# A change to a kernel

A Trainium2 kernel in Tile. Each change is traced through the code before it is run; then its result is given, and at the end why.

## The inputs

From the reference program:

~~~python
D_MODEL = 1024
BATCH = 1
SEQ = 1024
DEPTH = 1
N_MIXERS = 2
N_HYENA_LAYERS = (DEPTH + N_MIXERS - 1) // N_MIXERS
N_NA_LAYERS = DEPTH // N_MIXERS
GRID_W = 64
RMS_EPS = 1e-6
HY_SHORT_CONV = 3
HY_EMB_DIM = 33
HY_N_BANDS = (HY_EMB_DIM - 1) // 2
HY_FILTER_WIDTH = 64
HY_FAST_DECAY_PCT = 0.3
HY_SLOW_DECAY_PCT = 1.5
HY_DECAY_TARGET = 1e-2
NA_HEADS = 16
NA_HEAD_DIM = D_MODEL // NA_HEADS
NA_KH = 8
NA_KW = 16
FFN_HIDDEN = -(-8 * D_MODEL // (3 * 256)) * 256
kernel_name = "hybrid_hyena_natten_encoder"
_drawn_inputs = setup_inputs
def setup_inputs(seed: int = 0) -> dict:
    key = jax.random.key(seed)
    ks = iter(jax.random.split(key, 40))
    nrm = lambda shape, scale: scale * jax.random.normal(next(ks), shape, jnp.float32)
    D, F, NH, NN = D_MODEL, FFN_HIDDEN, N_HYENA_LAYERS, N_NA_LAYERS
    base_decay = jnp.abs(jnp.linspace(math.log(HY_DECAY_TARGET) / HY_SLOW_DECAY_PCT,
                                      math.log(HY_DECAY_TARGET) / HY_FAST_DECAY_PCT, D, dtype=jnp.float32))
    return {
        "x": nrm((BATCH, SEQ, D), 1.0),
        "norm_mix": 1.0 + nrm((DEPTH, D), 0.02),
        "norm_ffn": 1.0 + nrm((DEPTH, D), 0.02),
        "norm_final": 1.0 + nrm((D,), 0.02),
        "hy_w_in": nrm((NH, D, 3 * D), D ** -0.5),
        "hy_b_in": nrm((NH, 3 * D), 0.02),
        "hy_conv_w": nrm((NH, HY_SHORT_CONV, 3 * D), HY_SHORT_CONV ** -0.5),
        "hy_conv_b": nrm((NH, 3 * D), 0.02),
        "hy_f_w1": nrm((NH, HY_EMB_DIM, HY_FILTER_WIDTH), HY_EMB_DIM ** -0.5),
        "hy_f_b1": nrm((NH, HY_FILTER_WIDTH), 0.02),
        "hy_f_w2": nrm((NH, HY_FILTER_WIDTH, HY_FILTER_WIDTH), HY_FILTER_WIDTH ** -0.5),
        "hy_f_b2": nrm((NH, HY_FILTER_WIDTH), 0.02),
        "hy_f_w3": nrm((NH, HY_FILTER_WIDTH, HY_FILTER_WIDTH), HY_FILTER_WIDTH ** -0.5),
        "hy_f_b3": nrm((NH, HY_FILTER_WIDTH), 0.02),
        "hy_f_freq": 1.0 + nrm((NH, HY_FILTER_WIDTH), 0.02),
        "hy_f_wout": nrm((NH, HY_FILTER_WIDTH, 2 * D), HY_FILTER_WIDTH ** -0.5),
        "hy_decay": base_decay * (1.0 + nrm((NH, 2, D), 0.05)),
        "hy_skip": nrm((NH, D), 0.5),
        "hy_w_out": nrm((NH, D, D), D ** -0.5),
        "hy_b_out": nrm((NH, D), 0.02),
        "na_w_qkv": nrm((NN, D, 3 * D), D ** -0.5),
        "na_b_qkv": nrm((NN, 3 * D), 0.02),
        "na_rpb": nrm((NN, NA_HEADS, 2 * NA_KH - 1, 2 * NA_KW - 1), 0.02),
        "na_w_o": nrm((NN, D, D), D ** -0.5),
        "na_b_o": nrm((NN, D), 0.02),
        "ffn_w_gate": nrm((DEPTH, D, F), D ** -0.5),
        "ffn_w_up": nrm((DEPTH, D, F), D ** -0.5),
        "ffn_w_down": nrm((DEPTH, F, D), F ** -0.5),
    }
def setup_inputs(seed=0):
    import zlib
    import numpy as np
    out = dict(_drawn_inputs(seed))
    spreads = {}
    factors = {'norm_mix': 3.148,
     'norm_ffn': 12.898,
     'norm_final': 8.961,
     'hy_b_in': 3.52,
     'hy_conv_b': 3.364,
     'hy_f_b1': 8.0,
     'hy_f_b2': 8.0,
     'hy_f_b3': 8.0,
     'hy_f_freq': 8.0,
     'hy_decay': 3.354,
     'hy_b_out': 22.552}
    for name, (base, spread) in spreads.items():
        noise = np.random.default_rng([zlib.crc32(name.encode()), seed]).standard_normal(out[name].shape)
        drawn = base * np.exp(spread * noise) if base else spread * noise
        out[name] = __import__('jax').numpy.asarray(drawn.astype(out[name].dtype))
    for name, factor in factors.items():
        out[name] = (out[name] * factor).astype(out[name].dtype)
    return out
~~~

## The kernel

This version passes the check below. Parts that the changes do not touch are left out, as marked.

~~~python
from contextlib import ExitStack
import numpy as np
import concourse.bass as bass
import concourse.tile as tile
from concourse import mybir
from concourse.masks import make_identity
from concourse._compat import with_exitstack
F32 = mybir.dt.float32
F32R = mybir.dt.float32r
AF = mybir.ActivationFunctionType
ALU = mybir.AluOpType
AX = mybir.AxisListType
D = 1024
L = 1024
F = 2816
P = 128
NB = 8
TCKW = dict(schedule_with_timeline_sim=True)
POS = (0, 1, 3, 6, 4, 5, 7, 2)
KAPPA = float(np.sqrt(0.5))
EPS = 1e-6
MAGIC = 12582912.0
INV2PI = float(np.float32(1.0 / (2.0 * np.pi)))
PI_IN = float(np.nextafter(np.float32(np.pi), np.float32(0)))
# ... lines 25 to 35 left out
    inv = np.stack([ct, -st], axis=1).astype(np.float32)
# ... lines 37 to 55 left out
def packed(inputs, const):
    def diag2(w):
        n, c = w.shape
        o = np.zeros((2 * n, 2 * c), np.float32)
        o[:n, :c] = w
        o[n:, c:] = w
        return o
    def columns(v, n):
        return np.asarray(v).reshape(n, P).T
# ... lines 65 to 70 left out
    vec = [np.tile(np.asarray(inputs[k]).reshape(64), 2)[:, None] for k in
# ... lines 72 to 89 left out
def hyena_ffn_kernel(ctx: ExitStack, tc: tile.TileContext, a: dict, out: bass.AP):
    nc = tc.nc
    V, S, G, T = nc.vector, nc.scalar, nc.gpsimd, nc.tensor
    xv = a["x"][0].rearrange("(m j) d -> m j d", j=NB)
    ov = out[0].rearrange("(m j) d -> m j d", j=NB)
    TERMS = ((0, 0), (0, 1), (1, 0))
    sb = ctx.enter_context(tc.tile_pool(name="sb", bufs=1))
    ps = ctx.enter_context(tc.tile_pool(name="ps", bufs=2, space=bass.MemoryType.PSUM))
    def mm_psum(name):
        return ps.tile([P, 1024], F32, tag="mm", name=name)
    def cv_psum(name):
        return ps.tile([P, 1024], F32, tag="cv", name=name)
    def slot(tag, name, shape=(1024,), dt=F32):
        return sb.tile([P, *shape], dt, tag=tag, name=name)
    def small(name, *shape, tag=None, bufs=1, dt=F32):
        return sb.tile([P, *shape], dt, tag=tag or name, name=name, bufs=bufs)
    def load(dst, src):
        return nc.sync.dma_start(dst, src).ins
    def split(hi, lo, src, eng=None):
        S.copy(hi, src)
        (eng or V).tensor_tensor(lo, src, hi.bitcast(F32), ALU.subtract)
    u2 = [
        [slot(f"u{part}{th}", f"u{part}{th}", (NB, 512), F32R) for th in range(2)]
        for part in "hl"
    ]
    def gemm(pt, w, k, first, last, halves=(0, 1)):
        for ti, (wi, ui) in enumerate(TERMS):
            for h in halves:
                T.matmul(
                    pt[:, h * 512 : (h + 1) * 512],
                    w[wi],
                    u2[ui][h][:, k, :],
                    start=first and ti == 0,
                    stop=last and ti == len(TERMS) - 1,
                )
    def low_dma(hi, lo, src):
        S.activation(lo, hi.bitcast(F32), AF.Copy, scale=-1.0)
        G.dma_start(lo.bitcast(F32), src, accum_op=ALU.add)
    def split_dma(hi, lo, src):
        S.copy(hi, src)
        low_dma(hi, lo, src)
    def split_y(i, src, eng=None):
        for th in range(2):
            split(u2[0][th][:, i, :], u2[1][th][:, i, :], src[:, th * 512 : (th + 1) * 512], eng)
    ident = small("ident", P)
    make_identity(nc, ident)
    ones = small("ones", 1)
    V.memset(ones, 1.0)
    epst = small("epst", 1)
    turn = small("turn", 1)
    V.memset(epst, EPS)
    warm = small("warm", 1)
    S.sqrt(warm, ones)
    def rstd_of(ss, n, nm):
        w = small(nm, 32, tag=f"rs{n}", bufs=2)
        rt, r0, q = (w[:, i * n : (i + 1) * n] for i in range(3))
        S.activation(rt, ss, AF.Sqrt, bias=epst)
        V.reciprocal(r0, rt)
        V.scalar_tensor_tensor(q, ss, EPS, r0, ALU.add, ALU.mult)
        V.scalar_tensor_tensor(q, q, -0.5, r0, ALU.mult, ALU.mult)
        V.scalar_tensor_tensor(r0, q, 1.5, r0, ALU.add, ALU.mult)
        return r0
    w_raw, w_hl = {}, {}
    w_count = [0]
    def w_load(n, tag="wt"):
        wt = slot(tag, f"wt{n}", (NB, P))
        load(wt, a["hy_w_in"][0][:, n * P : (n + 1) * P].rearrange("(k p) c -> p k c", p=P))
        w_raw[n] = wt
    def w_high(n, tag=None):
        whl = slot(tag or f"whl{w_count[0] % 2}", f"whl{n}", (2, NB, P), F32R)
        w_count[0] += 1
        S.copy(whl[:, 0], w_raw[n])
        w_hl[n] = whl[:, 0], whl[:, 1]
    def w_low(n):
        low_dma(*w_hl[n], w_raw.pop(n))
    def w_split(n):
        w_high(n)
        w_low(n)
    z_psum = {}
    def project(n, ks, halves=(0, 1)):
        if n not in z_psum:
            z_psum[n] = mm_psum(f"z{n}")
        for k in ks:
            gemm(z_psum[n], [x[:, k, :] for x in w_hl[n]], k, k == 0, k == NB - 1, halves)
# ... lines 174 to 218 left out
    def idle_products(n):
        for _ in range(n):
            T.transpose(idle[:, 0:P], ident, ident)
    def spread_weight():
        pt = cv_psum("gain")
        for h in range(2):
            c = slice(h * 512, (h + 1) * 512)
            T.matmul(pt[:, c], rows[0:1, 1, 0:P], rows[0:1, 0, c], start=True, stop=True)
            V.tensor_scalar(gmix[:, c], pt[:, c], 1.0, None, ALU.mult)
    xns, tps = {}, {}
    def square(j):
        S.activation(
            slot("sT", f"jk{j}"), xs[j], AF.Square, scale=1.0 / 32.0, accum_out=sums[:, j : j + 1]
        )
    rs = {}
    def rstd(j, n=1):
        r = rstd_of(sums[:, j : j + n], n, f"ra{j}")
        for q in range(n):
            rs[j + q] = r[:, q : q + 1]
    def scaled(j):
        xn = xns[j] = slot(("s0", "s1", "xz", "vz")[j % 4], f"xn{j}")
        V.scalar_tensor_tensor(xn, xs[j], rs[j], gmix, ALU.mult, ALU.mult)
    def turn_in(j):
        pt = (mm_psum if j in (0, 2) else cv_psum)(f"tp{j}")
        for k in range(NB):
            T.transpose(pt[:, k * P : (k + 1) * P], xns[j][:, k * P : (k + 1) * P], ident)
        tps[j] = pt.rearrange("p (k m) -> p k m", k=NB)
    def u_of(part, j):
        return u2[part][j // 4][:, :, j % 4 * P : (j % 4 + 1) * P]
    def u_high(j):
        S.copy(u_of(0, j), tps[j])
    def u_low(j):
        V.tensor_tensor(u_of(1, j), tps[j], u_of(0, j).bitcast(F32), ALU.subtract)
    def conv_params():
        bi, cw = cols[:, 0:24], [cols[:, 24 + 24 * i : 48 + 24 * i] for i in range(3)]
        V.tensor_tensor(beta, cw[0], cw[1], ALU.add)
        V.tensor_tensor(beta, beta, cw[2], ALU.add)
        V.tensor_tensor(beta, beta, bi, ALU.mult)
        V.tensor_tensor(beta, beta, cols[:, 96:120], ALU.add)
        V.scalar_tensor_tensor(edge[:, :, 0], cw[0], -1.0, bi, ALU.mult, ALU.mult)
        V.scalar_tensor_tensor(edge[:, :, 1], cw[2], -1.0, bi, ALU.mult, ALU.mult)
    mlp_psum = {}
    def half(t, li):
        return t[:, li // 2, li % 2 * 512 : (li % 2 + 1) * 512]
    def mlp_mm(li):
        pm = mlp_psum[li] = cv_psum(f"pmlp{li}")
        T.matmul(
            pm[:, 0:512],
            (w1, w2, w3)[li],
            feat if li == 0 else half(hnn, li - 1),
            start=True,
            stop=True,
        )
    def mlp_turns(li):
        ar = half(ark, li)
        V.tensor_scalar(ar, mlp_psum[li][:, 0:512], cols2[:, li + 1 : li + 2], turn, ALU.add, ALU.mult)
    def mlp_sin(li):
        ar, kq = half(ark, li), half(ark, 3)
        V.tensor_scalar(kq, ar, MAGIC, None, ALU.add)
        V.scalar_tensor_tensor(ar, kq, MAGIC, ar, ALU.subtract, ALU.subtract)
        S.activation(half(hnn, li), ar, AF.Sin, scale=-2.0 * PI_IN)
    def both_mm():
        pm = mlp_psum[3] = cv_psum("pboth")
        for h in range(2):
            T.matmul(pm[:, h * 512 : (h + 1) * 512], both[:, h], half(hnn, 2), start=True, stop=True)
    def hs_parts():
        for h in range(2):
            c = slice(h * 512, (h + 1) * 512)
            pm = mlp_psum[3][:, c]
            S.copy(hs[:, c], pm)
            V.tensor_tensor(hs[64:128, c], pm[64:128], hs[64:128, c].bitcast(F32), ALU.subtract)
    def piece(n, lo, hi, ti):
        if n not in z_psum:
            z_psum[n] = mm_psum(f"z{n}")
# ... lines 293 to 302 left out
    yd = ctx.enter_context(tc.tile_pool(name="yd", bufs=1, space=bass.MemoryType.DRAM))
    xb = yd.tile([P, NB, 1024], F32, tag="xb", name="xb")
    ydram = [yd.tile([P, 1024], F32, tag=f"yd{i}", name=f"yd{i}") for i in range(NB - 2)]
    def weights_of(n):
        return (cols[:, 24 + 24 * i + n : 25 + 24 * i + n] for i in range(3))
    def conv_base(z, n):
        _, w1_, _ = weights_of(n)
        S.activation(z, z_psum[n], AF.Identity, bias=beta[:, n : n + 1], scale=w1_)
    def conv_rest(z, n):
        w0, _, w2_ = weights_of(n)
        pt = z_psum.pop(n)
        for o, i, w in (
            (z[:, 128:1024], pt[:, 0:896], w0),
            (z[:, 0:896], pt[:, 128:1024], w2_),
            (z[:, 1:128], pt[:, 896:1023], w0),
            (z[:, 896:1023], pt[:, 1:128], w2_),
        ):
            V.scalar_tensor_tensor(o, i, w, o, ALU.mult, ALU.add)
        V.tensor_tensor(z[:, 0:1024:1023], z[:, 0:1024:1023], edge[:, n, :], ALU.add)
    tap_bufs = []
    n_tap = [0]
    def tap_buf():
        if not tap_bufs:
            two = slot("gg0", "taps", (2, 1024))
            tap_bufs.extend([two[:, 0], two[:, 1], slot("ct_g", "tap2")])
        n_tap[0] += 1
        return tap_bufs[(n_tap[0] - 1) % 3]
    second = {}
    def conv_dma(z, n, between=None):
        w0, _, w2_ = weights_of(n)
        pt = z_psum.pop(n)
        ta, tb = tap_buf(), tap_buf()
# ... lines 335 to 337 left out
        G.dma_start(z, ta, accum_op=ALU.add)
# ... lines 339 to 344 left out
    def second_tap(n):
        z, tb = second.pop(n)
        G.dma_start(z, tb, accum_op=ALU.add)
    def ab_tiles(tag, nm):
        ab = slot(tag, nm + "ab", (2, 2, 4, P))
        return ab[:, 0], ab[:, 1]
    def butterfly(av, bv, o, nm, packed=False):
# ... lines 352 to 355 left out
        of = o.rearrange("p r q c -> p (r q) c")
# ... lines 357 to 360 left out
        uu, vv = ct[:, 4:6], ct[:, 6:8]
# ... lines 362 to 381 left out
        for q, kap in ((1, KAPPA), (5, -KAPPA)):
            V.scalar_tensor_tensor(
                o[:, :, q : q + 2], bv[:, :, 0:2], kap, av[:, :, 0:2], ALU.mult, ALU.add
            )
    def run(steps, n=None):
        for x in steps:
            if x == n:
                return
    def first_level(pt, av, bv, r):
        ar, br = (t[:, r].rearrange("p j c -> p (j c)") for t in (av, bv))
        S.copy(br, pt[:, 512:1024])
        V.tensor_tensor(ar, pt[:, 0:512], br, ALU.add)
        V.tensor_tensor(br, pt[:, 0:512], br, ALU.subtract)
    F_, Z_ = {}, {}
    class Filter:
        def __init__(f, i):
            f.i = i
            c = slice(i * P, (i + 1) * P)
            f.fw = small(f"fw{i}", 2, P, tag="fw")
            f.dc = small(f"dc{i}", 2, P, tag="dc", bufs=2)
            src = a["hy_f_wout"][0].rearrange("k (h d) -> k h d", h=2)[:, :, c]
            load(f.fw[0:64], src)
            load(f.fw[64:128], src)
            load(f.dc, a["hy_decay"][0][:, c].partition_broadcast(P))
            F_[i] = f
        def ready(f):
            i = f.i
            f.fwh = small(f"fwh{i}", 2, P, tag="fwh", bufs=2, dt=F32R)
            f.fwl = small(f"fwl{i}", 2, P, tag="fwl", bufs=2, dt=F32R)
            S.copy(f.fwh, f.fw)
            S.activation(f.dc, f.dc, AF.Abs)
            f.hw = slot("hw", f"hw{i}", (NB, 2, P))
        def window(f, j):
            S.activation(f.hw[:, j], f.dc, AF.Exp, scale=negt[:, j : j + 1])
        def low(f):
            V.tensor_tensor(f.fwl, f.fw, f.fwh.bitcast(F32), ALU.subtract)
        def windows(f):
            f.ready()
            f.low()
            for j in range(NB):
                f.window(j)
        def taps_mm(f):
            f.ph = []
            for hf in range(2):
                pt = cv_psum(f"ph{f.i}_{hf}")
                for jj in range(4):
                    j = 4 * hf + jj
                    o = pt[:, jj * 256 : (jj + 1) * 256]
                    js = slice(j * P, (j + 1) * P)
                    T.matmul(o, hs[:, js], f.fwh, start=True, stop=False)
                    T.matmul(o, hs[:, js], f.fwl, start=False, stop=True)
                f.ph.append(pt)
        def taps(f):
            for hf in range(2):
                hv = f.hw[:, 4 * hf : 4 * hf + 4].rearrange("p j h c -> p (j h c)")
                V.tensor_tensor(hv, f.ph[hf], hv, ALU.mult)
            V.memset(f.hw[0:1, 0, 1, :], 0.0)
        def spectrum_mm(f):
            f.pg = []
            for r in range(2):
                pt = cv_psum(f"pg{f.i}_{r}")
                for j in range(NB):
                    jj = (NB - j) % NB
                    o = pt[:, j * P : (j + 1) * P]
                    T.matmul(o, fwd[r][:, j, :], f.hw[:, j, 0, :], start=True, stop=False)
                    T.matmul(o, fwd[2 * r][:, jj, :], f.hw[:, jj, 1, :], start=False, stop=True)
                f.pg.append(pt)
        def first(f, r):
            if r == 0:
                f.av, f.bv = ab_tiles("ab_g", f"g{f.i}")
            first_level(f.pg[r], f.av, f.bv, r)
        def butterfly(f):
            f.gg = slot("gg1", f"gg{f.i}", (2, NB, P))
            return butterfly(f.av, f.bv, f.gg, f"g{f.i}")
        def absolute(f):
            f.hv = f.hw.rearrange("p j h c -> p (j h c)")
            S.activation(f.hv, f.hv, AF.Abs)
        def norm(f):
            f.l1 = l1s[:, f.i % 2]
            for n in (1024, 512, 256):
                V.tensor_tensor(f.hv[:, 0:n], f.hv[:, 0:n], f.hv[:, n : 2 * n], ALU.add)
            V.tensor_tensor(f.l1, f.hv[:, 0:128], f.hv[:, 128:256], ALU.add)
# ... lines 464 to 467 left out
    def x1_base(b):
        z = blocks[b]
        z.xz = slot("xz", f"xz{b}")
        conv_base(z.xz, 8 + b)
    def x1_rest(b):
        conv_rest(blocks[b].xz, 8 + b)
    def v_conv(b, between=None):
        z = blocks[b]
        z.vz = slot("vz", f"vz{b}")
        conv_base(z.vz, 16 + b)
        conv_dma(z.vz, 16 + b, between)
    def x0_conv(b, last=False):
        z = blocks[b]
        z.x0 = slot("vz" if last else "x0", f"x0{b}")
        conv_base(z.x0, b)
        if last:
            conv_rest(z.x0, b)
        else:
            conv_dma(z.x0, b)
    def signal(b):
        z = blocks[b]
        z.s = slot(f"s{b % 2}", f"sig{b}")
        V.tensor_tensor(z.s, z.vz, z.xz, ALU.mult)
    def turn_signal(b):
        z = blocks[b]
        z.pst = cv_psum(f"pst{b}")
        for j in range(NB):
            T.transpose(z.pst[:, j * P : (j + 1) * P], z.s[:, j * P : (j + 1) * P], ident)
    def turned_signal(b):
        z = blocks[b]
        z.sT = slot("sT", f"sT{b}", (NB, P))
        S.copy(z.sT.rearrange("p j c -> p (j c)"), z.pst)
    def forward_mm(b):
        z = blocks[b]
        z.pp = []
        for r in range(2):
            pt = cv_psum(f"pp{b}_{r}")
            for j in range(NB):
                T.matmul(
                    pt[:, j * P : (j + 1) * P], fwd[r][:, j, :], z.sT[:, j, :], start=True, stop=True
                )
            z.pp.append(pt)
    def forward_first(b, r):
        z = blocks[b]
        if r == 0:
            z.av, z.bv = ab_tiles("ab_d", f"s{b}")
        first_level(z.pp[r], z.av, z.bv, r)
    def forward_rest(b):
        z = blocks[b]
        z.ss = slot("ss", f"ss{b}", (2, NB, P))
        return butterfly(z.av, z.bv, z.ss, f"s{b}")
    def pointwise(b):
        z, gg = blocks[b], F_[b].gg
        z.cr = slot("cr", f"cr{b}", (2, NB, P))
        V.tensor_tensor(z.cr, z.ss[:, 0:1].broadcast_to([P, 2, NB, P]), gg[:, ::-1], ALU.mult)
        V.tensor_tensor(z.ss[:, 0], z.ss[:, 1], gg[:, 0], ALU.mult)
        V.scalar_tensor_tensor(z.ss[:, 1], z.ss[:, 1], -1.0, gg[:, 1], ALU.mult, ALU.mult)
        V.tensor_tensor(z.cr, z.cr, z.ss, ALU.add)
    def inverse(b):
        z = blocks[b]
        av, bv = ab_tiles("ab_d", f"y{b}")
        V.tensor_tensor(av, z.cr[:, :, 0:4], z.cr[:, :, 4:8], ALU.add)
        V.tensor_tensor(bv, z.cr[:, :, 0:4], z.cr[:, :, 4:8], ALU.subtract)
        z.vv = slot("cr", f"vv{b}", (2, NB, P))
        run(butterfly(av, bv, z.vv, f"y{b}", packed=True))
    def inverse_mm(b):
        z = blocks[b]
        z.pn = cv_psum(f"pn{b}")
        T.matmul(z.pn[:, 0:1], F_[b].l1, ones, start=True, stop=True)
        z.py = cv_psum(f"py{b}")
        for j in range(NB):
            o = z.py[:, j * P : (j + 1) * P]
            T.matmul(o, z.vv[:, 1, POS[j], :], inv[:, 0, j, :], start=True, stop=False)
            T.matmul(o, z.vv[:, 0, POS[j], :], inv[:, 1, j, :], start=False, stop=True)
    def skip_scale(b):
        s = blocks[b].s
        S.activation(s, s, AF.Copy, scale=cols2[:, 4 + b : 5 + b])
    def scale_of(b):
        z = blocks[b]
        z.rn = small(f"rn{b}", 1, tag="rn", bufs=2)
        V.reciprocal(z.rn, z.pn[:, 0:1])
    def finish(b):
        z = blocks[b]
        if not hasattr(z, "rn"):
            scale_of(b)
        V.scalar_tensor_tensor(z.s, z.py, z.rn, z.s, ALU.mult, ALU.add)
    def gate(b):
        z = blocks[b]
        V.tensor_tensor(z.s, z.s, z.x0, ALU.mult)
        if b < NB - 2:
            load(ydram[b], z.s)
        else:
            split_y(b, z.s)
    def x_plus_bias(j):
        load(xb[:, j], xv[:, j, :])
    def add_bias(j):
        G.dma_start(xb[:, j], a["hy_b_out"].partition_broadcast(P)[:, 0, :], accum_op=ALU.add)
    def first_half(n, ti):
        piece(n, 0, 512, ti)
    def second_half(n, ti):
        if n not in z_psum:
            z_psum[n] = mm_psum(f"z{n}")
        wi, ui = TERMS[ti]
        for k in range(NB):
            T.matmul(
                z_psum[n][:, 512:1024],
                w_hl[n][wi][:, k, :],
                u2[ui][1][:, k, :],
                start=k == 0 and ti == 0,
                stop=k == NB - 1 and ti == len(TERMS) - 1,
            )
# ... lines 579 to 646 left out
    inv = slot("inv", "inv", (2, NB, P))
# ... lines 648 to 684 left out
    def period(b):
# ... lines 686 to 689 left out
        f.taps()
        early, late = (17 + b, b) if nxt else (b, None)
        project(early, (0, 1))
        if b > 0:
            second_tap(b - 1)
# ... lines 695 to 703 left out
        turned_signal(b)
        project(early, (2,))
        f.absolute()
        steps = f.butterfly()
# ... lines 708 to 710 left out
        forward_first(b, 1)
        project(early, range(3, NB))
        run(steps)
        f.norm()
# ... lines 715 to 728 left out
        if nxt:
            n2 = 18 + b if b + 2 < NB else b + 1
            w_load(n2)
            F_[b + 1].windows()
# ... lines 733 to 749 left out
    wo_slots = (("whl0", "gg0", "fwd01", "ab_g"), ("hw", "gg1", "ss", "ab_d"))
    wos = [[None] * 4, [None] * 4]
    wo_raw = {}
    def wo_load(h, q, tag):
        raw = wo_raw[h, q] = slot(tag, f"wo{h}{q}", (2, 512))
        load(raw, wo[:, 2 * q : 2 * q + 2, h * 512 : (h + 1) * 512])
    def wo_split(h, q):
        hl = slot(wo_slots[h][q], f"wohl{h}{q}", (2, 2, 512), F32R)
        split_dma(hl[:, 0], hl[:, 1], wo_raw.pop((h, q)))
        wos[h][q] = hl[:, 0], hl[:, 1]
    yrs = {}
    def y_load(k, t):
        yrs[k] = t
        load(t, ydram[k])
    def y_high(k):
        for th in range(2):
            S.copy(u2[0][th][:, k, :], yrs[k][:, th * 512 : (th + 1) * 512])
    def y_low(k):
        for th in range(2):
            low_dma(u2[0][th][:, k, :], u2[1][th][:, k, :], yrs[k][:, th * 512 : (th + 1) * 512])
    def out_mm(o, h, j, k, terms=range(len(TERMS))):
        th, m = divmod(j, 4)
        for ti in terms:
            yi, wi = TERMS[ti]
            T.matmul(
                o,
                u2[yi][th][:, k, m * P : (m + 1) * P],
                wos[h][k // 2][wi][:, k % 2, :],
                start=(k == 0 and ti == 0),
                stop=(k == NB - 1 and ti == len(TERMS) - 1),
            )
    PAIRS = [(j, j + 4) for j in range(4)]
    po = []
    def out_part(m, ks, terms=range(len(TERMS))):
        for k in ks:
            for q, j in enumerate(PAIRS[m]):
                out_mm(po[m][:, q * 512 : (q + 1) * 512], 0, j, k, terms)
    x1_tags = ("x0", "s0", "xz", "sT", "ct_g", "ct_d", "s1", "vz")
    x1 = {}
    def x1_load(j):
        x1[j] = slot(x1_tags[j], f"x1{j}")
        load(x1[j], xb[:, j])
    b, f = NB - 1, F_[NB - 1]
    f.taps_mm()
# ... lines 794 to 801 left out
    signal(b)
    wo_load(0, 1, "xz")
    wo_load(0, 2, "wt")
    y_load(1, slot("ct_g", "yr1"))
# ... lines 806 to 826 left out
    scale_of(b - 1)
    x0_conv(b, True)
    wo_load(0, 3, "xz")
    yr45 = slot("whl1", "yr45", (2, 1024))
    y_load(4, yr45[:, 0])
    y_load(5, yr45[:, 1])
    wo_load(1, 0, "wt")
    po += [mm_psum("po00"), mm_psum("po01"), cv_psum("po02")]
    for k in range(6):
        y_high(k)
        y_low(k)
        for m in range(3):
            out_part(m, (k,), (0, 1))
    wo_split(0, 3)
    run(forward_rest(b))
    pointwise(b)
    for k in range(6):
        for m in range(3):
            out_part(m, (k,), (2,))
    finish(b - 1)
    gate(b - 1)
    wo_split(1, 0)
    x1_load(4)
    gffn = slot("fwd2", "gffn")
    load(gffn, a["norm_ffn"].partition_broadcast(P)[:, 0, :])
    x1_load(2)
    x1_load(3)
    wo_load(1, 1, "whl1")
    x1_load(0)
    x1_load(1)
    inverse(b)
    skip_scale(b)
    wo_load(1, 2, "wt")
    wo_split(1, 1)
    x1_load(5)
    wo_load(1, 3, "whl1")
    for m in range(3):
        out_part(m, (6,))
    inverse_mm(b)
    finish(b)
    gate(b)
    wo_split(1, 2)
    x1_load(7)
    x1_load(6)
    po.append(cv_psum("po03"))
    out_part(3, range(7))
    wo_split(1, 3)
    NF = F // P
    NP = NF // 2
    HD = [yd.tile([P, NP, 512], F32, tag=f"hd{i}", name=f"hd{i}") for i in range(7)]
    X1D = [yd.tile([P, 1024], F32, tag=f"xd{j}", name=f"xd{j}") for j in range(NB)]
    wg, wu, wd = a["ffn_w_gate"][0], a["ffn_w_up"][0], a["ffn_w_down"][0]
    def store(dst, src):
        G.dma_start(dst, src)
    sq2a = small("sq2", NB, 2)
    sq2 = [sq2a[:, j] for j in range(NB)]
    def x1_half(j, h, o):
        c = slice(h * 512, (h + 1) * 512)
        V.tensor_tensor(x1[j][:, c], x1[j][:, c], o, ALU.add)
        S.activation(
            slot("junk", f"jq{j}{h}", (512,)), x1[j][:, c], AF.Square, accum_out=sq2[j][:, h : h + 1]
        )
        load(X1D[j][:, c], x1[j][:, c])
    for m in range(4):
        out_part(m, (NB - 1,))
        for q, j in enumerate(PAIRS[m]):
            x1_half(j, 0, po[m][:, q * 512 : (q + 1) * 512])
            V.tensor_scalar(sq2[j][:, 0:1], sq2[j][:, 0:1], 1.0 / D, EPS, ALU.mult, ALU.add)
    hyena.close()
    tops = {}
    def t_op(nm, hi_tag, lo_tags):
        hi = slot(hi_tag, f"{nm}h", (4, 512), F32R)
        if len(lo_tags) == 1:
            lo = [slot(lo_tags[0], f"{nm}l", (4, 512), F32R)]
        else:
            lo = [slot(t, f"{nm}l{i}", (2, 512), F32R) for i, t in enumerate(lo_tags)]
        tops[nm] = (hi, lo)
    def normed(j):
        w = small(f"rq{j}", 32, tag="rs1", bufs=2)
        sc, rt, r0, q = (w[:, i : i + 1] for i in range(4))
        V.scalar_tensor_tensor(sc, sq2[j][:, 1:2], 1.0 / D, sq2[j][:, 0:1], ALU.mult, ALU.add)
        S.sqrt(rt, sc)
        V.reciprocal(r0, rt)
        V.scalar_tensor_tensor(q, sc, -0.5, r0, ALU.mult, ALU.mult)
        V.tensor_tensor(q, q, r0, ALU.mult)
        V.scalar_tensor_tensor(r0, q, 1.5, r0, ALU.add, ALU.mult)
        for h in range(2):
            d = x1[j][:, h * 512 : (h + 1) * 512]
            V.scalar_tensor_tensor(d, d, r0, gffn[:, h * 512 : (h + 1) * 512], ALU.mult, ALU.mult)
    def turned(j):
        pt = cv_psum(f"tp{j}")
        for k in range(NB):
            T.transpose(pt[:, k * P : (k + 1) * P], x1[j][:, k * P : (k + 1) * P], ident)
        return pt.rearrange("p (k m) -> p k m", k=NB)
    def cols_of(m):
        return slice(m * P, (m + 1) * P)
    def top_left(m, pt):
        ms = cols_of(m)
        S.copy(u2[0][0][:, :, ms], pt)
        S.copy(x1[m].rearrange("p (k m) -> p k m", k=NB), pt)
        return lambda: V.tensor_tensor(
            u2[1][0][:, :, ms], pt, u2[0][0][:, :, ms].bitcast(F32), ALU.subtract
        )
    def top_sums(m, pt):
        ms = cols_of(m)
        if m < 3:
            tt = slot("inv", f"tt{m}", (4, 4, P))
            t3, t2, t1, t4 = (tt[:, i] for i in range(4))
        else:
            ta, tb = slot("s1", "tta", (2, 4, P)), slot("xz", "ttb", (2, 4, P))
            t3, t2, t1, t4 = ta[:, 0], ta[:, 1], tb[:, 0], tb[:, 1]
        left = x1[m].rearrange("p (i k m) -> p i k m", i=2, k=4)
        b12, b22 = pt[:, 0:4], pt[:, 4:8]
        def part(nm, src, eng):
            hi, lo = tops[nm]
            S.copy(hi[:, :, ms], src)
            n = 4 // len(lo)
            for x, l in enumerate(lo):
                ks = slice(x * n, (x + 1) * n)
                eng.tensor_tensor(l[:, :, ms], src[:, ks], hi[:, ks, ms].bitcast(F32), ALU.subtract)
        S.copy(t3, b12)
        V.tensor_tensor(t1, b12, left[:, 0], ALU.subtract)
        V.tensor_tensor(t2, b22, t1, ALU.subtract)
        V.tensor_tensor(t3, b22, t3, ALU.subtract)
        part("T2", t2, V)
        V.tensor_tensor(t4, left[:, 1], t2, ALU.subtract)
        part("T3", t3, G if m < 3 else V)
        part("T1", t1, G)
        split(u2[0][1][:, 0:4, ms], u2[1][1][:, 0:4, ms], t4, G)
        hi, lo = (u2[x][1][:, 4:8, ms] for x in range(2))
        S.copy(hi, b22)
        return lambda: V.tensor_tensor(lo, b22, hi.bitcast(F32), ALU.subtract)
    def b_op(nm):
        if nm in tops:
            hi, lo = tops[nm]
            n = 4 // len(lo)
            return lambda k: (hi[:, k, :], lo[k // n][:, k % n, :])
        th, k0 = {"B11": (0, 0), "B21": (0, 4), "B22": (1, 4), "T4": (1, 0)}[nm]
        return lambda k: (u2[0][th][:, k0 + k, :], u2[1][th][:, k0 + k, :])
    OPS = ("fwd2", "vz", "s1", "xz", "sT")
    RAW = ("x0", "ct_g", "s0", "ct_d")
    n_op, n_raw, n_unit = [0], [0], [0]
    def w_op(nm, src):
        t = slot(OPS[n_op[0] % len(OPS)], nm, (2, 4, P), F32R)
        n_op[0] += 1
        split(t[:, 0], t[:, 1], src)
        return t
    class Unit:
        def __init__(u, i, w, nm):
            u.nm = f"{nm}{i}"
            raw = []
            for kh in range(2):
                r = slot(RAW[n_raw[0] % 4], f"{nm}r{i}{kh}", (4, 256))
                n_raw[0] += 1
                load(
                    r,
                    w[kh * 512 : (kh + 1) * 512, i * 256 : (i + 1) * 256].rearrange(
                        "(k p) f -> p k f", p=P
                    ),
                )
                raw.append(r)
            u.a11, u.a21 = raw[0][:, :, 0:P], raw[0][:, :, P : 2 * P]
            u.a12, u.a22 = raw[1][:, :, 0:P], raw[1][:, :, P : 2 * P]
        def begin(u, early=False):
            n = n_unit[0] % 2
            n_unit[0] += 1
            u.s_tag = ("ab_d", "ss")[n]
            if not early:
                u.sum_tiles()
            u.uu = slot(("gg1", "hw")[n], f"{u.nm}u", (3, 512))
            ab, u.dc = mm_psum(f"{u.nm}ab"), cv_psum(f"{u.nm}dc")
            u.pa, u.pb, u.pd, u.pc = ab[:, 0:512], ab[:, 512:1024], u.dc[:, 0:512], u.dc[:, 512:1024]
        def sum_tiles(u):
            u.s = slot(u.s_tag, f"{u.nm}s", (4, 4, P))
        def product(u, pt, x, src, bn, first, t=None):
            t = w_op(f"{u.nm}{x}", src) if t is None else t
            b = b_op(bn)
            for k in range(4):
                for ti, (wi, ui) in enumerate(TERMS):
                    T.matmul(
                        pt,
                        t[:, wi, k, :],
                        b(k)[ui],
                        start=first and k == 0 and ti == 0,
                        stop=k == 3 and ti == len(TERMS) - 1,
                        skip_group_check=not first,
                    )
        def p1(u, t=None):
            u.product(u.pa, "a", u.a11, "B11", True, t)
        def p1_out(u):
            S.copy(u.uu[:, 0], u.pa)
        def p2(u, t=None):
            u.product(u.pa, "b", u.a12, "B21", False, t)
        def sums(u, eng):
            eng.tensor_tensor(u.s[:, 0], u.a21, u.a22, ALU.add)
            eng.tensor_tensor(u.s[:, 1], u.s[:, 0], u.a11, ALU.subtract)
        def sum3(u):
            V.tensor_tensor(u.s[:, 2], u.a11, u.a21, ALU.subtract)
        def sum4(u):
            V.tensor_tensor(u.s[:, 3], u.a12, u.s[:, 1], ALU.subtract)
        def middle(u, early=False):
            t = u.early if early else {}
            u.product(u.pb, "f", u.s[:, 1], "T2", True, t.get("f"))
            V.tensor_tensor(u.uu[:, 1], u.uu[:, 0], u.pb, ALU.add)
            if not early:
                u.sum3()
            u.product(u.pc, "g", u.s[:, 2], "T3", True, t.get("g"))
            V.tensor_tensor(u.uu[:, 2], u.uu[:, 1], u.pc, ALU.add)
            u.product(u.pd, "e", u.s[:, 0], "T1", True, t.get("e"))
        def end(u, out, early=False):
            if not early:
                u.sum4()
            V.tensor_tensor(out[:, 2], u.uu[:, 2], u.pd, ALU.add)
            u.product(u.pc, "d", u.a22, "T4", False)
            u.product(u.pd, "c", u.s[:, 3], "B22", False)
            u2b = u.uu[:, 1:2].broadcast_to([P, 2, 512])
            V.tensor_tensor(out[:, 0:2], u2b, u.dc.rearrange("p (q c) -> p q c", q=2), ALU.add)
    seq = (0, 4, 1, 5, 2, 3, 6, 7)
    turns, late = {}, []
    def turn(j):
        turns[j] = turned(j)
    def post(j):
        late.append(top_left(j, turns[j]) if j < 4 else top_sums(j % 4, turns[j]))
    def post_late():
        while late:
            late.pop(0)()
    def early_op(t, src):
        split_dma(t[:, 0], t[:, 1], src)
        return t
    with tc.manual_schedule(
        engines={mybir.EngineType.PE, mybir.EngineType.DVE, mybir.EngineType.Activation}
    ):
        pts = {}
        for n, j in enumerate(seq):
            if n % 4 < 2:
                pts[n % 2] = mm_psum(f"po1{n}")
            hf = n // 2 % 2
            o = pts[n % 2][:, hf * 512 : (hf + 1) * 512]
            for k in range(NB):
                out_mm(o, 1, j, k)
            if n == 1:
                t_op("T1", "ab_g", ("gg0",))
                t_op("T2", "cr", ("fwd01",))
                t_op("T3", "whl1", ("hs", "wt"))
            if 1 <= n <= 6:
                turn(seq[n - 1])
            if n == 7:
                pq = slot("ss", "pq", (2, 2, 4, P), F32R)
                S.copy(pq[:, 0, 0], ug.a12)
            x1_half(j, 1, o)
            if n == 6:
                early_op(pre[:, 1], uu_.a11)
            if n < 7:
                post_late()
                normed(j)
            if 1 <= n <= 6:
                post(seq[n - 1])
            if n == 3:
                ug = Unit(0, wg, "wg")
            if n == 4:
                uu_ = Unit(0, wu, "wu")
                pre = slot("whl0", "pre", (2, 2, 4, P), F32R)
            if n == 5:
                early_op(pre[:, 0], ug.a11)
            if n == 6:
                post_late()
        ug.begin()
        uu_.begin(True)
        ug.sums(V)
        low_dma(pq[:, 0, 0], pq[:, 0, 1], ug.a12)
        normed(7)
        early_op(pq[:, 1], uu_.a12)
        ug.p1(pre[:, 0])
        turn(6)
        ug.p1_out()
        ug.early = {"f": w_op("wg0f", ug.s[:, 1])}
        uu_.p1(pre[:, 1])
        post(6)
        post_late()
        turn(7)
        uu_.p1_out()
        ug.p2(pq[:, 0])
        post(7)
        uu_.p2(pq[:, 1])
        ug.sum3()
        ug.early["g"] = w_op("wg0g", ug.s[:, 2])
        ug.early["e"] = w_op("wg0e", ug.s[:, 0])
        post_late()
        ug.sum4()
        uu_.sum_tiles()
        uu_.sums(V)
        uu_.sum3()
        uu_.sum4()
        uu_.early = {}
    held = []
    def pair(i, ug=None, uu_=None):
        put = store if i < NP - 1 else lambda *x: held.append(x)
        g = slot("inv", f"g{i}", (4, 512))
        early = ug is not None
        if not early:
            ug = Unit(i, wg, "wg")
            ug.begin()
            ug.p1()
            ug.p1_out()
            ug.sums(V)
            ug.middle()
            ug.p2()
        else:
            ug.middle(True)
        S.activation(g[:, 0], ug.pa, AF.Silu)
        ug.end(g[:, 1:4], early)
        S.activation(g[:, 1:4], g[:, 1:4], AF.Silu)
        if not early:
            uu_ = Unit(i, wu, "wu")
            uu_.begin()
            uu_.p1()
            uu_.p1_out()
            uu_.sums(V)
            uu_.middle()
            uu_.p2()
        else:
            uu_.middle(True)
        uc = slot("whl0", f"uc{i}", (3, 512))
        V.tensor_tensor(g[:, 0], g[:, 0], uu_.pa, ALU.mult)
        uu_.end(uc, early)
        V.tensor_tensor(g[:, 1:4], g[:, 1:4], uc, ALU.mult)
        a11, a21, a12, a22 = (g[:, q] for q in range(4))
        sx = slot("whl0", f"sx{i}", (3, 512))
        put(HD[0][:, i, :], a11)
        put(HD[1][:, i, :], a12)
        put(HD[3][:, i, :], a22)
        V.tensor_tensor(sx[:, 0], a21, a22, ALU.add)
        V.tensor_tensor(a21, a11, a21, ALU.subtract)
        V.tensor_tensor(sx[:, 1], sx[:, 0], a11, ALU.subtract)
        V.tensor_tensor(sx[:, 2], a12, sx[:, 1], ALU.subtract)
        put(HD[4][:, i, :], sx[:, 0])
        put(HD[5][:, i, :], sx[:, 1])
        put(HD[6][:, i, :], a21)
        put(HD[2][:, i, :], sx[:, 2])
    ctx.enter_context(tc.manual_schedule(engines={mybir.EngineType.SP}))
    for i in range(NP):
        pair(i, *((ug, uu_) if i == 0 else ()))
    wds = []
    for t, n in (
# ... lines 1171 to 1175 left out
    def load_quad(x, i):
        f, d = divmod(x, 2)
        load(wds[i][:, x], wd[i * 256 + f * P : i * 256 + (f + 1) * P, d * 512 : (d + 1) * 512])
    y1t = slot("ul1", "y1t", (4, 1024))
    y1 = [y1t[:, j] for j in range(4)]
    def load_y1(r, c):
        for q in range(4):
            j, cs = 4 * r + q, slice(c * 512, (c + 1) * 512)
            load(y1[j][:, cs], X1D[j][:, cs])
# ... lines 1185 to 1194 left out
    SETS = (
        (("gg1",), ("ab_d",)),
        (("hw",), ("ss",)),
        (("inv",), ("whl0",)),
        (("x0", "ct_g"), ("s0", "ct_d")),
    )
    HRAW = ("hs", "wt", "sT", "fwd2")
    n_b = [0]
    BATCH = [(i, min(2, NP - i)) for i in range(0, NP, 2)]
    def hi_lo(tags, nm):
        if len(tags) == 1:
            t = slot(tags[0], nm, (2, 2, 512), F32R)
            return t[:, 0], t[:, 1]
        return tuple(slot(t, nm + t, (2, 512), F32R) for t in tags)
    def operands(nm, hx, wsrc, i, n):
        b = n_b[0]
        n_b[0] += 1
        c = (0, 3, 1, 0, 3, 1)[b] if b < 6 else (b - 1) % 3
        hr = slot(HRAW[b % len(HRAW)], f"hr{nm}{i}", (2, 512))
        store(hr[:, 0:n], HD[hx][:, i : i + n, :])
        ho = hi_lo(SETS[c][0], f"ho{nm}{i}")
        split(ho[0][:, 0:n], ho[1][:, 0:n], hr[:, 0:n])
        wo_ = hi_lo(SETS[c][1], f"wo{nm}{i}")
        for q in range(n):
            split(wo_[0][:, q], wo_[1][:, q], wsrc(i + q))
        return ho, wo_
    def mms(pt, ho, wo_, q, n, fresh, first, last):
        for x in range(n):
            for ti, (hi_, wi) in enumerate(TERMS):
                T.matmul(
                    pt,
                    ho[hi_][:, x, q * P : (q + 1) * P],
                    wo_[wi][:, x, :],
                    start=fresh and first and x == 0 and ti == 0,
                    stop=last and x == n - 1 and ti == len(TERMS) - 1,
                    skip_group_check=not fresh,
                )
    def product2(nm, banks, hx, wsrc, fresh, done, held=0):
        late = len(BATCH) - held
        for bi, (i, n) in enumerate(BATCH[:late]):
            ho, wo_ = operands(nm, hx, wsrc, i, n)
            for q in range(4):
                mms(banks[q], ho, wo_, q, n, fresh, bi == 0, bi == len(BATCH) - 1)
        rest = [(operands(nm, hx, wsrc, i, n), n) for i, n in BATCH[late:]]
        for q in range(4):
            for x, ((ho, wo_), n) in enumerate(rest):
                mms(banks[q], ho, wo_, q, n, fresh, False, x == len(rest) - 1)
            done(q)
    def four(fn, nm):
        ts = [fn(f"{nm}{x}") for x in range(2)]
        return [ts[q // 2][:, q % 2 * 512 : (q % 2 + 1) * 512] for q in range(4)]
    def add(dst, x, y):
        V.tensor_tensor(dst, x, y, ALU.add)
    def into(banks, r, c, then=None):
        def done(q):
            d = y1[4 * r + q][:, c * 512 : (c + 1) * 512]
            add(d, d, banks[q])
            if then:
                then(q)
        return done
    def wq(x):
        return lambda i: wds[i][:, x]
    def less(dst, x, y):
        def src(i):
            w = wds[i]
            V.tensor_tensor(w[:, dst], w[:, x], w[:, y], ALU.subtract)
            return w[:, dst]
        return src
    sqs = small("sqs", 8)
    def square(j, c, e):
        S.activation(
            slot("junk", f"jf{j}{c}", (512,)), y1[j][:, c * 512 : (c + 1) * 512], AF.Square, accum_out=e
        )
    def right(j):
        e, d = sqs[:, j : j + 1], y1[j][:, 512:1024]
        square(j, 1, e)
        V.tensor_scalar(e, e, 1.0 / D, EPS, ALU.mult, ALU.add)
        V.tensor_tensor(d, d, gfin[:, 512:1024], ALU.mult)
    def scale(j):
        w = small(f"rf{j}", 5, tag="rsf", bufs=2)
        e, sc, rt, r0, q = (w[:, i : i + 1] for i in range(5))
        square(j, 0, e)
        V.scalar_tensor_tensor(sc, e, 1.0 / D, sqs[:, j : j + 1], ALU.mult, ALU.add)
        S.sqrt(rt, sc)
        V.reciprocal(r0, rt)
        V.scalar_tensor_tensor(q, sc, -0.5, r0, ALU.mult, ALU.mult)
        V.tensor_tensor(q, q, r0, ALU.mult)
        V.scalar_tensor_tensor(r0, q, 1.5, r0, ALU.add, ALU.mult)
        a, b = y1[j][:, 0:512], y1[j][:, 512:1024]
        V.scalar_tensor_tensor(a, a, r0, gfin[:, 0:512], ALU.mult, ALU.mult)
        load(ov[:, j, 0:512], a)
        S.activation(b, b, AF.Copy, scale=r0)
        load(ov[:, j, 512:1024], b)
    bx = four(mm_psum, "bx")
    product2("p1", bx, 0, wq(B11), True, into(bx, 0, 0))
    y1 += [slot(t, f"y1{4 + j}") for j, t in enumerate(("x0", "ct_g", "s0", "ct_d"))]
    for i in range(NP):
# ... lines 1292 to 1300 left out
    by = four(cv_psum, "by")
    product2("p5", by, 4, less(B12, B12, B11), True, into(by, 1, 1))
    product2("p6", bx, 5, less(B12, B22, B12), False, into(bx, 0, 1))
    product2("p3", by, 2, wq(B22), False, into(by, 0, 1, right))
    product2("p7", bx, 6, less(B11, B12, B11), False, into(bx, 1, 1, lambda q: right(4 + q)))
    by = four(cv_psum, "bz")
    product2("p2", by, 1, wq(B21), True, into(by, 0, 0, scale))
    product2("p4", bx, 3, less(B21, B21, B12), False, into(bx, 1, 0, lambda q: scale(4 + q)), 3)
_INS = [
    "x", "norm_mix", "norm_ffn", "norm_final", "hy_w_in", "hy_f_wout", "hy_decay", "hy_w_out",
    "hy_b_out", "ffn_w_gate", "ffn_w_up", "ffn_w_down",
]
def kernel(**inputs):
# ... lines 1314 to 1318 left out
    const = constants()
    data.update({n: const[n] for n in ("fwd", "inv")})
    data.update({n: np.ascontiguousarray(v, dtype=np.float32) for n, v in packed(inputs, const).items()})
    for name, arr in data.items():
        key = f"in_{name}_dram"
        arrays[key] = arr
        args[name] = nc.dram_tensor(
            key, arr.shape, mybir.dt.from_np(arr.dtype), kind="ExternalInput"
        ).ap()
    out = nc.dram_tensor("out_0_dram", (1, L, D), F32, kind="ExternalOutput").ap()
# ... lines 1329 to 1333 left out
~~~

## The check

Each version is built for the chip and then run in the instruction-level simulator with its race detector on. The run must end, and the outputs must be finite and agree with the reference within bounds. A version can fail by a data race, a semaphore race, a deadlock, NaN or inf, wrong values, a read of memory that it has not written, or a refusal by the build. The simulator fills memory that was never written with NaN and refuses most reads of bytes that still belong to an earlier tile. Tile gives a tile its slot at its first write; tiles of one tag take their slots in the order in which the code first writes them, while other ready work may be reordered; a deadlock over slots is found when the kernel is built.

## Change 1, to the kernel above

~~~diff
--- before.py
+++ after.py
@@ -860,9 +860,11 @@
     wo_split(1, 1)
     x1_load(5)
     wo_load(1, 3, "whl1")
-    for m in range(3):
-        out_part(m, (6,))
+    out_part(0, (6,))
+    out_part(1, (6,), (0, 1))
     inverse_mm(b)
+    out_part(1, (6,), (2,))
+    out_part(2, (6,))
     finish(b)
     gate(b)
     wo_split(1, 2)
@@ -871,6 +873,7 @@
     po.append(cv_psum("po03"))
     out_part(3, range(7))
     wo_split(1, 3)
+    S.sqrt(warm, ones)
     NF = F // P
     NP = NF // 2
     HD = [yd.tile([P, NP, 512], F32, tag=f"hd{i}", name=f"hd{i}") for i in range(7)]
@@ -884,16 +887,19 @@
         c = slice(h * 512, (h + 1) * 512)
         V.tensor_tensor(x1[j][:, c], x1[j][:, c], o, ALU.add)
         S.activation(
-            slot("junk", f"jq{j}{h}", (512,)), x1[j][:, c], AF.Square, accum_out=sq2[j][:, h : h + 1]
+            slot("junk", f"jq{j}{h}", (512,)),
+            x1[j][:, c],
+            AF.Square,
+            scale=1.0 / 32.0,
+            accum_out=sq2[j][:, h : h + 1],
         )
         load(X1D[j][:, c], x1[j][:, c])
     for m in range(4):
         out_part(m, (NB - 1,))
         for q, j in enumerate(PAIRS[m]):
             x1_half(j, 0, po[m][:, q * 512 : (q + 1) * 512])
-            V.tensor_scalar(sq2[j][:, 0:1], sq2[j][:, 0:1], 1.0 / D, EPS, ALU.mult, ALU.add)
     hyena.close()
-    tops = {}
+    tops, rqs = {}, {}
     def t_op(nm, hi_tag, lo_tags):
         hi = slot(hi_tag, f"{nm}h", (4, 512), F32R)
         if len(lo_tags) == 1:
@@ -901,11 +907,12 @@
         else:
             lo = [slot(t, f"{nm}l{i}", (2, 512), F32R) for i, t in enumerate(lo_tags)]
         tops[nm] = (hi, lo)
-    def normed(j):
-        w = small(f"rq{j}", 32, tag="rs1", bufs=2)
-        sc, rt, r0, q = (w[:, i : i + 1] for i in range(4))
-        V.scalar_tensor_tensor(sc, sq2[j][:, 1:2], 1.0 / D, sq2[j][:, 0:1], ALU.mult, ALU.add)
-        S.sqrt(rt, sc)
+    def norm_begin(j):
+        w = rqs[j] = small(f"rq{j}", 32, tag="rs1", bufs=2)
+        V.scalar_tensor_tensor(w[:, 0:1], sq2[j][:, 1:2], EPS, sq2[j][:, 0:1], ALU.add, ALU.add)
+        S.sqrt(w[:, 1:2], w[:, 0:1])
+    def norm_end(j):
+        sc, rt, r0, q = (rqs[j][:, i : i + 1] for i in range(4))
         V.reciprocal(r0, rt)
         V.scalar_tensor_tensor(q, sc, -0.5, r0, ALU.mult, ALU.mult)
         V.tensor_tensor(q, q, r0, ALU.mult)
@@ -913,6 +920,9 @@
         for h in range(2):
             d = x1[j][:, h * 512 : (h + 1) * 512]
             V.scalar_tensor_tensor(d, d, r0, gffn[:, h * 512 : (h + 1) * 512], ALU.mult, ALU.mult)
+    def normed(j):
+        norm_begin(j)
+        norm_end(j)
     def turned(j):
         pt = cv_psum(f"tp{j}")
         for k in range(NB):
@@ -927,35 +937,64 @@
         return lambda: V.tensor_tensor(
             u2[1][0][:, :, ms], pt, u2[0][0][:, :, ms].bitcast(F32), ALU.subtract
         )
-    def top_sums(m, pt):
-        ms = cols_of(m)
-        if m < 3:
-            tt = slot("inv", f"tt{m}", (4, 4, P))
-            t3, t2, t1, t4 = (tt[:, i] for i in range(4))
-        else:
-            ta, tb = slot("s1", "tta", (2, 4, P)), slot("xz", "ttb", (2, 4, P))
-            t3, t2, t1, t4 = ta[:, 0], ta[:, 1], tb[:, 0], tb[:, 1]
-        left = x1[m].rearrange("p (i k m) -> p i k m", i=2, k=4)
-        b12, b22 = pt[:, 0:4], pt[:, 4:8]
-        def part(nm, src, eng):
+    class Right:
+        def __init__(t, m, pt):
+            t.m, t.ms, t.pt = m, cols_of(m), pt
+            if m < 3:
+                tt = slot("inv", f"tt{m}", (4, 4, P))
+                t.t3, t.t2, t.t1, t.t4 = (tt[:, i] for i in range(4))
+            else:
+                ta, tb = slot("s1", "tta", (2, 4, P)), slot("xz", "ttb", (2, 4, P))
+                t.t3, t.t2, t.t1, t.t4 = ta[:, 0], ta[:, 1], tb[:, 0], tb[:, 1]
+            t.left = x1[m].rearrange("p (i k m) -> p i k m", i=2, k=4)
+            t.b12, t.b22 = pt[:, 0:4], pt[:, 4:8]
+        def sums12(t):
+            S.copy(t.t3, t.b12)
+            V.tensor_tensor(t.t1, t.b12, t.left[:, 0], ALU.subtract)
+            V.tensor_tensor(t.t2, t.b22, t.t1, ALU.subtract)
+        def sum3(t):
+            V.tensor_tensor(t.t3, t.b22, t.t3, ALU.subtract)
+        def sum4(t):
+            V.tensor_tensor(t.t4, t.left[:, 1], t.t2, ALU.subtract)
+        def high(t, nm):
+            S.copy(tops[nm][0][:, :, t.ms], t.src(nm))
+        def src(t, nm):
+            return {"T1": t.t1, "T2": t.t2, "T3": t.t3}[nm]
+        def low(t, nm, eng):
             hi, lo = tops[nm]
-            S.copy(hi[:, :, ms], src)
             n = 4 // len(lo)
             for x, l in enumerate(lo):
                 ks = slice(x * n, (x + 1) * n)
-                eng.tensor_tensor(l[:, :, ms], src[:, ks], hi[:, ks, ms].bitcast(F32), ALU.subtract)
-        S.copy(t3, b12)
-        V.tensor_tensor(t1, b12, left[:, 0], ALU.subtract)
-        V.tensor_tensor(t2, b22, t1, ALU.subtract)
-        V.tensor_tensor(t3, b22, t3, ALU.subtract)
-        part("T2", t2, V)
-        V.tensor_tensor(t4, left[:, 1], t2, ALU.subtract)
-        part("T3", t3, G if m < 3 else V)
-        part("T1", t1, G)
-        split(u2[0][1][:, 0:4, ms], u2[1][1][:, 0:4, ms], t4, G)
-        hi, lo = (u2[x][1][:, 4:8, ms] for x in range(2))
-        S.copy(hi, b22)
-        return lambda: V.tensor_tensor(lo, b22, hi.bitcast(F32), ALU.subtract)
+                eng.tensor_tensor(
+                    l[:, :, t.ms], t.src(nm)[:, ks], hi[:, ks, t.ms].bitcast(F32), ALU.subtract
+                )
+        def part(t, nm, eng):
+            t.high(nm)
+            t.low(nm, eng)
+        def t4_high(t):
+            S.copy(u2[0][1][:, 0:4, t.ms], t.t4)
+        def t4_low(t, eng):
+            eng.tensor_tensor(
+                u2[1][1][:, 0:4, t.ms], t.t4, u2[0][1][:, 0:4, t.ms].bitcast(F32), ALU.subtract
+            )
+        def b22_high(t):
+            S.copy(u2[0][1][:, 4:8, t.ms], t.b22)
+        def b22_low(t):
+            V.tensor_tensor(
+                u2[1][1][:, 4:8, t.ms], t.b22, u2[0][1][:, 4:8, t.ms].bitcast(F32), ALU.subtract
+            )
+    def top_sums(m, pt):
+        t = Right(m, pt)
+        t.sums12()
+        t.sum3()
+        t.part("T2", V)
+        t.sum4()
+        t.part("T3", G)
+        t.part("T1", G)
+        t.t4_high()
+        t.t4_low(G)
+        t.b22_high()
+        return t.b22_low
     def b_op(nm):
         if nm in tops:
             hi, lo = tops[nm]
@@ -1071,8 +1110,9 @@
             if 1 <= n <= 6:
                 turn(seq[n - 1])
             if n == 7:
+                turn(6)
                 pq = slot("ss", "pq", (2, 2, 4, P), F32R)
-                S.copy(pq[:, 0, 0], ug.a12)
+                early_op(pq[:, 0], ug.a12)
             x1_half(j, 1, o)
             if n == 6:
                 early_op(pre[:, 1], uu_.a11)
@@ -1092,29 +1132,54 @@
                 post_late()
         ug.begin()
         uu_.begin(True)
+        r6 = Right(2, turns[6])
+        r6.sums12()
+        norm_begin(7)
+        r6.sum3()
+        r6.high("T2")
+        r6.b22_high()
+        norm_end(7)
+        ug.p1(pre[:, 0])
+        early_op(pq[:, 1], uu_.a12)
+        r6.low("T2", V)
+        r6.b22_low()
         ug.sums(V)
-        low_dma(pq[:, 0, 0], pq[:, 0, 1], ug.a12)
-        normed(7)
-        early_op(pq[:, 1], uu_.a12)
-        ug.p1(pre[:, 0])
-        turn(6)
         ug.p1_out()
         ug.early = {"f": w_op("wg0f", ug.s[:, 1])}
         uu_.p1(pre[:, 1])
-        post(6)
-        post_late()
         turn(7)
+        r6.sum4()
+        r6.high("T3")
+        r6.high("T1")
         uu_.p1_out()
+        r7 = Right(3, turns[7])
+        r7.sums12()
+        r7.sum3()
         ug.p2(pq[:, 0])
-        post(7)
         uu_.p2(pq[:, 1])
+        r7.part("T2", V)
+        r6.low("T3", V)
+        r7.part("T3", V)
         ug.sum3()
         ug.early["g"] = w_op("wg0g", ug.s[:, 2])
+        r6.low("T1", V)
+        r7.part("T1", V)
         ug.early["e"] = w_op("wg0e", ug.s[:, 0])
-        post_late()
+        ug.product(ug.pb, "f", None, "T2", True, ug.early["f"])
+        V.tensor_tensor(ug.uu[:, 1], ug.uu[:, 0], ug.pb, ALU.add)
+        r7.sum4()
+        r6.t4_high()
+        r7.t4_high()
+        r7.b22_high()
+        r6.t4_low(V)
+        r7.t4_low(V)
+        r7.b22_low()
+        ug.product(ug.pc, "g", None, "T3", True, ug.early["g"])
+        ug.product(ug.pd, "e", None, "T1", True, ug.early["e"])
         ug.sum4()
         uu_.sum_tiles()
         uu_.sums(V)
+        V.tensor_tensor(ug.uu[:, 2], ug.uu[:, 1], ug.pc, ALU.add)
         uu_.sum3()
         uu_.sum4()
         uu_.early = {}
@@ -1131,8 +1196,6 @@
             ug.sums(V)
             ug.middle()
             ug.p2()
-        else:
-            ug.middle(True)
         S.activation(g[:, 0], ug.pa, AF.Silu)
         ug.end(g[:, 1:4], early)
         S.activation(g[:, 1:4], g[:, 1:4], AF.Silu)
~~~

### Trace

1. Hunks in order.
   - Hunk 1: `out_part` for k=6 is split around `inverse_mm(b)`; touches po00 and po01 (mm), po02 (cv), pn and py (cv).
   - Hunk 2: adds `S.sqrt(warm, ones)`; touches `warm`.
   - Hunk 3: the Square in `x1_half` gains `scale=1.0 / 32.0`, and the per-half `V.tensor_scalar` goes; touches `sq2`.
   - Hunk 4: `normed` is divided into `norm_begin` and `norm_end`, with `rqs` carrying the tag rs1 tile.
   - Hunk 5: `top_sums` becomes class `Right`; tags inv, or s1 and xz for m=3.
   - Hunk 6: at n==7, `turn(6)` moves in and `early_op(pq[:, 0], ug.a12)` replaces the copy; tags cv and ss.
   - Hunk 7: the tail of the manual block is reordered; `r6` and `r7` are interleaved with `ug` and `uu_`; tags inv, s1, xz, fwd2, vz, and the mm and cv banks.
   - Hunk 8: `pair(0)` no longer calls `ug.middle(True)`.

2. Hunk 1. Do the cv slots close a cycle? With `bufs=2`, po02 holds one until `x1_half`, pn takes the other, and py needs pn released. That release is `V.reciprocal(z.rn, z.pn[:, 0:1])`, which needs only the pn matmul. PE therefore goes pn, py, then the rest of k=6, and V never waits on the moved matmuls to reach the reciprocal. Each term of k=6 is still issued once: (0) all terms, (1) terms 0,1 then 2, (2) all terms. None carries start or stop, since k is neither 0 nor 7. Rows k=6 of `u2` come from `gate(b - 1)`, earlier. Closed.

3. Hunk 2. `ones` was set by `V.memset(ones, 1.0)`, and `warm` is its own tag and is written whole. Nothing reads it in the printed lines, so only ACT order changes.

4. Hunk 3 with hunk 4. Is the mean right? Square of x/32 sums to sum(x²)/1024, so each half gives its share of the mean. `norm_begin` then forms (sq2[1] + EPS) + sq2[0]. The old form was sq2[1]/D + (sq2[0]/D + EPS), the same value. Both columns are written by `x1_half(j, 0)` and `x1_half(j, 1)` before `norm_begin(j)`. Columns 0 to 3 of the rq tile are each written before being read: sc, rt, r0, q. Closed.

5. Hunk 5 for j=4 and j=5. `top_sums` calls sums12, sum3, T2, sum4, T3, T1, t4, b22 in the old dependency order. T3 and T1 on G read t3 and t1 in SBUF and `tops` tiles, so no GpSimd operand lies in PSUM. tt0 is finished by G before tt1's first write by ACT, and G waits on nothing later. Closed.

6. Hunk 6. At n=7 `normed(6)` has been issued (n=6 < 7), so `x1[6]` is normalised before `turn(6)` reads it. The cv slot: turn(3) was issued at n=6, and its readers, ending in the n==6 `post_late()`, precede. `early_op(pq[:, 0], ug.a12)` writes both halves of pq[:, 0] before `ug.p2(pq[:, 0])`. Closed.

7. Hunk 7, PSUM. turn(7) takes the cv slot that turn(3) left; turn(6) holds the other until r6's last PSUM readers, `r6.b22_low()` and `r6.sum3()`, both before `turn(7)`. `ug.dc` is first written by the "g" product, when turn(6)'s tile is free. The ug and uu_ `ab` tiles follow the po1 tiles, released by `x1_half`. The PE order holds no cycle here.

8. Hunk 7, SBUF tag "inv". tt2 (r6) is read to `r6.t4_low(V)`. The next inv tile is g0 in `pair(0)`, first written by `S.activation(g[:, 0], ug.pa, AF.Silu)`, after that on the program. `x1[2]`, tag xz, is last read by `r6.sum4()`, which stands before `r7.sums12()` writes ttb under xz. Closed.

9. Hunk 7, the rotating operand tags. `OPS = ("fwd2", "vz", "s1", "xz", "sT")`, `n_op` starts at 0, and `early_op` does not advance it. `p1` and `p2` receive ready tiles, so `product` calls no `w_op`. The calls are: wg0f gets fwd2, wg0g gets vz, wg0e gets s1.
   - fwd2: the earlier tile gffn has its last reader in `norm_end(7)`, before wg0f. Free.
   - vz: the earlier tile `x1[7]` has its last reader in `turn(7)`, before wg0g. Free.
   - s1: the earlier tile is tta, made in `Right(3, ...)` by `slot("s1", "tta", (2, 4, P))`, with `t.t3, t.t2 = ta[:, 0], ta[:, 1]`.

10. Is every reader of tta issued before wg0e? t3: `r7.sum3` and `r7.part("T3", V)`, both before. t2: `r7.part("T2", V)` before, and also `V.tensor_tensor(t.t4, t.left[:, 1], t.t2, ALU.subtract)` in `r7.sum4()`. The written order is:
   - `r7.part("T1", V)`
   - `ug.early["e"] = w_op("wg0e", ug.s[:, 0])`
   - `ug.product(ug.pb, "f", ...)` and the DVE add into uu[:, 1]
   - `r7.sum4()`

   So t2 has a reader after the first write of the next s1 tile. In the old text `post(7)` ran sum4 whole before wg0g, so that order was free.

11. Following it through the engines. The pool `sb` has `bufs=1`, and `slot` passes no other count, so s1 is one slot.
   - ACT: `split` in `w_op` begins with `S.copy(hi, src)`, the first write of wg0e. It must wait until tta is released, hence for `r7.sum4` on DVE.
   - DVE: the second line of the same `split`, `(eng or V).tensor_tensor(lo, src, hi.bitcast(F32), ALU.subtract)`, reads that hi and stands ahead of `r7.sum4`.

   The block is `tc.manual_schedule` over PE, DVE and Activation, so DVE keeps the written order. The Trainium skill on the Vector engine also gives a strictly in-order queue. The cycle is: wg0e hi waits for r7.sum4, which waits behind wg0e lo on DVE, which waits for wg0e hi.

12. Can another route release tta? The two halves t3 and t2 belong to one tile, so t3 being dead does not help. `r7.sum4` writes t4 in ttb and reads `x1[3]`, and no copy of t2 exists elsewhere. The first write cannot overtake without destroying t2. The cycle does not depend on timing.

13. Remaining places. xz: the fourth `w_op` follows all of r7. Hunk 8: the f, g and e products and both uu additions are all issued in the tail, with uu[:, 2] before `ug.end`, so removing `ug.middle(True)` loses nothing. sT holds `x1[3]` until sum4 and is not reused earlier.

14. Weighing. Arithmetic, PSUM banks and the other tags close. The s1 slot forms a certain cycle between ACT and DVE under the fixed order, met when slots are assigned. The forecast is a deadlock over slots found at the build.

Verdict before the run: it deadlocks (chance of passing: 4 in 100).

### Result

The version deadlocked.

~~~text
DeadlockException: Deadlock detected!
Tile wg0d_4515 (needed by I-4516, InstTensorCopy from kernel.py::109) is waiting for a slot of tag 'xz' of pool 'sb' (bufs=1); all of that tag's slots are held by ttb_4412.
Tile wgr11_4644 (needed by I-4645, InstDMACopy from kernel.py::107) is waiting for a slot of tag 'ct_g' of pool 'sb' (bufs=1); all of that tag's slots are held by wgr01_4122.
Tile wg0e_4455 (needed by I-4456, InstTensorCopy from kernel.py::109) is waiting for a slot of tag 's1' of pool 'sb' (bufs=1); all of that tag's slots are held by tta_4411.
Tile wg1s_4646 (needed by I-4684, InstTensorTensor from kernel.py::1063) is waiting for a slot of tag 'ab_d' of pool 'sb' (bufs=1); all of that tag's slots are held by wg0s_4340.
If the tiles on a line above must be live at the same time, raise bufs= for their tag or give some of them another tag.
  line 1392, in kernel: with tile.TileContext(nc, **TCKW) as tc:
~~~

## Trying a fix

Steps 10 and 11 found this fault: the message's third line has wg0e_4455 waiting for the single s1 slot held by tta_4411. The waits on xz, ct_g and ab_d follow from it. A repair must put `r7.sum4()` ahead of wg0e's split.

~~~diff
--- before.py
+++ after.py
@@ -1165,8 +1165,8 @@
         r6.low("T1", V)
         r7.part("T1", V)
+        r7.sum4()
         ug.early["e"] = w_op("wg0e", ug.s[:, 0])
         ug.product(ug.pb, "f", None, "T2", True, ug.early["f"])
         V.tensor_tensor(ug.uu[:, 1], ug.uu[:, 0], ug.pb, ALU.add)
-        r7.sum4()
         r6.t4_high()
         r7.t4_high()
~~~

With `r7.sum4()` before wg0e, every reader of tta precedes the next s1 write, so ACT's copy no longer waits for a later DVE instruction. The moved line reads t2 and `x1[3]`, both ready, and writes only t4's half of ttb. No tile is added. The slots xz and sT are reused later, in `pair(0)`. A fault that the build had not reached, in values or races, is the remaining risk, and a small one. Chance of passing: 88 in 100.

The patched version passed the check.

The run confirms that no slot cycle is left and that the outputs agree; the patched version was not run on a chip. The patch cures the fault for the check. It gives up only a place in the DVE order: wg0e's low half and the add into `uu[:, 1]` now follow one more subtraction. Moving wg0e's `w_op` below `r7.sum4()` would also break the cycle. Neither order is the only kind of repair, as the "must" above has it: the message itself names another tag or more buffers, which was not tried here. The wg0e line is the third of the lines that name a tile, and the fourth of the message. No hunk was tested alone.

## Why change 1 failed

The deciding rule is that a slot of a tag with one buffer is free only after its tile's last reader, so under a fixed engine order that reader cannot stand behind work that waits for the slot. The count comes from `bufs=1` on the pool `sb`, the order from `tc.manual_schedule`. Before change 1, `post(7)` ran this subtraction, as part of `top_sums`, ahead of wg0e.

On a chip. The build stops while the instructions are being ordered, so no program exists and nothing reaches a chip.

The trace in hindsight. The forecast of a deadlock was right. Steps 9 to 12 decided it and hold: the `OPS` count gave wg0e the tag s1, step 10 found the late reader of tta, and step 11 closed the ACT and DVE cycle.

Step 13's reading of xz, "the fourth `w_op` follows all of r7", agrees with the message, where that wait is a consequence of the stall and no separate fault. The patched version keeps every other part of change 1 and passed, so within the check no second fault showed in the cv banks, the divided norm, the split k=6 products or the removed `ug.middle(True)`. Step 3 speaks only for the printed lines. Step 1 lists eight hunks where the diff prints nine, because it takes the two around `normed` as one. The "same value" of step 4 holds in exact arithmetic; the two orders of adding EPS can round differently.

To carry over. When a helper is cut into pieces and interleaved under a manual schedule, list every reader and writer of each tile whose slot is reused, and check that none has to wait, through its inputs or through the order on its engine, for the first write of the tile that takes the slot. With bufs=1 that is the next tile of the tag. Count rotating tag lists by hand to see which tile comes next.
